# A change to a kernel

A Trainium2 kernel in raw Bass. Each change is traced through the code before it is run; then its result is given, and at the end why.

## The inputs

From the reference program:

~~~python
D_MODEL = 1024
BATCH = 1
SEQ = 256
DEPTH = 2
N_HEADS = 8
HEAD_DIM = 128
N_KV_HEADS = 2
Q_PER_KV = N_HEADS // N_KV_HEADS
ATTN_WIDTH = N_HEADS * HEAD_DIM
KV_WIDTH = N_KV_HEADS * HEAD_DIM
IDX_HEADS = 8
IDX_DIM = 64
TOPK_MAX = 256
Q_BLOCK = 128
ROPE_THETA = 500000.0
ROPE_FRACTION = 4
SSD_EXPAND = 2
SSD_INNER = SSD_EXPAND * D_MODEL
SSD_HEAD_DIM = 64
SSD_HEADS = SSD_INNER // SSD_HEAD_DIM
SSD_GROUPS = 4
SSD_HEADS_PER_GROUP = SSD_HEADS // SSD_GROUPS
SSD_STATE = 128
SSD_CONV = 4
SSD_CHUNK = 128
SSD_CONV_DIM = SSD_INNER + 2 * SSD_GROUPS * SSD_STATE
FFN_DIM = 2816
FFN_CONV = 3
NORM_EPS = 1e-6
IN_SPLITS = (ATTN_WIDTH, KV_WIDTH, KV_WIDTH, IDX_HEADS * IDX_DIM, IDX_DIM, IDX_HEADS,
             SSD_INNER, SSD_CONV_DIM, SSD_HEADS, D_MODEL, D_MODEL)
IN_COLS = (ATTN_WIDTH + 2 * KV_WIDTH + IDX_HEADS * IDX_DIM + IDX_DIM + IDX_HEADS
           + SSD_INNER + SSD_CONV_DIM + SSD_HEADS + 2 * D_MODEL)
GRID_W = 64
CTX_LEN = 256
HEAD_DIM_2 = 64
def setup_inputs(seed=0):
    out = dict(first_inputs(seed))
    for name, value in second_inputs(seed + 1).items():
        if name != "x":
            out[name + "_2"] = value
    return out
def setup_inputs(seed=0):
    import zlib
    import numpy as np
    out = dict(_drawn_inputs(seed))
    spreads = {}
    factors = {'ffn_conv_b': 2.752,
     'norm_mix_2': 2.781,
     'mla_q_norm_2': 5.552,
     'mla_kv_norm_2': 2.765,
     'gqa_q_norm_2': 8.0,
     'gqa_k_norm_2': 7.544,
     'na_rpb_2': 8.0,
     'moe_b_rg_2': 5.751,
     'moe_b_re_2': 5.723}
    for name, (base, spread) in spreads.items():
        noise = np.random.default_rng([zlib.crc32(name.encode()), seed]).standard_normal(out[name].shape)
        drawn = base * np.exp(spread * noise) if base else spread * noise
        out[name] = __import__('jax').numpy.asarray(drawn.astype(out[name].dtype))
    for name, factor in factors.items():
        out[name] = (out[name] * factor).astype(out[name].dtype)
    return out
~~~

## The kernel

This version passes the check below. Parts that the changes do not touch are left out, as marked.

~~~python
from contextlib import ExitStack
import numpy as np
import concourse.bass as bass
from concourse import mybir
F32 = mybir.dt.float32
U32 = mybir.dt.uint32
ALU = mybir.AluOpType
ACT = mybir.ActivationFunctionType
AX = mybir.AxisListType
P = 128
D = 1024
KD = D // P
SEQ = 256
TT = SEQ // P
# ... lines 15 to 17 left out
HEADS, HD, KVH = 8, 128, 2
IH, IDM = 8, 64
TOPK = min(256, SEQ // 4)
INNER, SHD, SHEADS, GROUPS, STATE = 2048, 64, 32, 4, 128
# ... lines 22 to 34 left out
HA, NOPE, ROPE, VA, QL, KVL = 8, 64, 32, 64, 384, 256
HB, KVB, HD2 = 8, 2, 64
HC = 16
NT2 = 4
GRID_W, WIN_R, WIN_C = 64, 8, 16
EXPERTS, EG, NGR, DE = 32, 8, 4, 512
CAP = 128
# ... lines 42 to 55 left out
PR = {}
# ... lines 57 to 92 left out
    rows = SEQ // GRID_W
# ... lines 94 to 101 left out
    where, cols, at = {}, [], 0
# ... lines 103 to 105 left out
        cols.append(np.ascontiguousarray(a, dtype=np.float32).reshape(P, w))
        at += w
    return np.concatenate(cols, 1), where
CONST, CONST_AT = shape_constants()
class Signal:
    def __init__(self, ctx, nc, name):
        self.sem = ctx.enter_context(nc.semaphore(name))
        self.name = name
        self.count = 0
    def mark(self, ins, by=1):
        self.count += by
        return (self, self.count)
class Buf:
    def __init__(self, t):
        self.t = t
        self.free = []
class Turn:
    def __init__(self, bufs):
        self.bufs = bufs
        self.n = 0
    def next(self):
        b = self.bufs[self.n % len(self.bufs)]
        self.n += 1
        return b
# ... lines 130 to 138 left out
def pipeline(parts, depth, aside=(), every=1):
# ... lines 140 to 152 left out
    for _ in aside:
        pass
RING = 5
class Core:
    def __init__(self, nc, ctx, A, name="", like=None, slots=None):
        self.nc, self.ctx, self.A = nc, ctx, A
# ... lines 159 to 163 left out
        self.plan, self.landings, self.taken, self.spread = [], {}, 0, []
        self.rest = []
        if like is None:
            self.waited, self.names = {}, [0]
            self.begin()
            self.slots = [ctx.enter_context(nc.sbuf_tensor(f"wslot{i}", [P, 4096], F32)) for i in range(RING)]
            self.banks = Turn([Buf(ctx.enter_context(nc.psum_tensor(f"bank{i}", [P, 512], F32))) for i in range(8)])
# ... lines 171 to 177 left out
    def sb(self, name, shape, dt=F32, ctx=None):
        self.names[0] += 1
        return (ctx or self.ctx).enter_context(self.nc.sbuf_tensor(f"{name}_{self.names[0]}", shape, dt))
    def turn(self, ctx, name, n, shape, dt=F32):
        return Turn([Buf(self.sb(f"{name}{i}", shape, dt, ctx)) for i in range(n)])
    def begin(self):
        self.stretch = self.nc.Block()
        self.block = self.stretch.__enter__()
# ... lines 186 to 193 left out
        at, shape = CONST_AT[name]
# ... lines 195 to 210 left out
        for due in self.due(eng, (sig, sig.count) if sig.count else None, *deps):
# ... lines 212 to 214 left out
        for _ in range(len(self.rest) if most is None else min(most, len(self.rest))):
# ... lines 216 to 220 left out
        marks = [(s, s.count) for s in [self.pe, self.dve, self.act, self.pool] + self.moved.bufs if s.count]
        self.settled = marks
        @self.block.tensor
        def _(e):
            for due in self.due(e, *marks):
                e.wait_ge(*due)
        @self.block.vector
        def _(e):
            for due in self.due(e, *marks):
                e.wait_ge(*due)
        @self.block.scalar
        def _(e):
            for due in self.due(e, *marks):
                e.wait_ge(*due)
        @self.block.gpsimd
        def _(e):
            for due in self.due(e, *marks):
                e.wait_ge(*due)
# ... lines 239 to 281 left out
        _, kc, n, _, _, _ = parts[0]
# ... lines 283 to 320 left out
    def tokens_out(self, tiles, xT, n_tiles, deps, use, cols=None):
        banks = [self.banks.next() for _ in range(n_tiles)]
        done = [None] * n_tiles
# ... lines 324 to 344 left out
    def features_out(self, key, xT, width, deps, use, extra=None):
        i, w, landed = self.take(key)
        kc, n = w.shape[1], w.shape[2]
        mark = None
# ... lines 349 to 364 left out
        junk, st = ctx_bufs
# ... lines 366 to 377 left out
        def _(v):
            for due in self.due(v, self.m1):
                v.wait_ge(*due)
            self.m2 = self.dve.mark(v.reciprocal(s.t[:, 2:3], s.t[:, 1:2]).then_inc(self.dve.sem, 1))
# ... lines 382 to 385 left out
        def _(v):
            for due in self.due(v, m, *deps):
                v.wait_ge(*due)
            self.m3 = self.dve.mark(v.tensor_scalar(dst, src, inv, None, ALU.mult).then_inc(self.dve.sem, 1))
        s.free = [self.m3]
# ... lines 391 to 403 left out
        b.free = [use(b.t, m)]
# ... lines 405 to 408 left out
            def _(act):
                for due in self.due(act, *deps):
                    act.wait_ge(*due)
                self.mc = self.act.mark(act.activation(dst, src, ACT.Copy).then_inc(self.act.sem, 1))
        else:
            @self.block.vector
            def _(v):
                for due in self.due(v, *deps):
                    v.wait_ge(*due)
                self.mc = self.dve.mark(v.tensor_copy(dst, src).then_inc(self.dve.sem, 1))
        return self.mc
    def rope(self, w, src, dst, cos, sin, interleaved, *deps):
        h, rot = src.shape[1], src.shape[2]
        a, b = w["ropea"].next(), w["ropeb"].next()
        at = a.t[:, 0:h * rot].rearrange("p (h r) -> p h r", h=h)
# ... lines 424 to 430 left out
        (s1, s2), (b1, b2), (n1, n2) = halves(src), halves(bt), halves(sinb)
        @self.block.vector
        def _(v):
            for due in self.due(v, *deps, *a.free, *b.free):
                v.wait_ge(*due)
            self.dve.mark(v.tensor_tensor(at, src, cosb, ALU.mult).then_inc(self.dve.sem, 1))
            self.dve.mark(v.tensor_tensor(b1, s2, n1, ALU.mult).then_inc(self.dve.sem, 1))
            for due in self.due(v, self.dve.mark(v.tensor_tensor(b2, s1, n2, ALU.mult).then_inc(self.dve.sem, 1))):
                v.wait_ge(*due)
# ... lines 440 to 451 stand in the diff
                pe.wait_ge(*due)
            self.ma = self.pe.mark(pe.matmul(b.t[:, 0:nk], q, k, start=True, stop=True).then_inc(self.pe.sem, 1))
        ready = self.ma
        b.free = None
        yield
        s, st = w["prob"].next(), w["stat"].next()
# ... lines 458 to 530 stand in the diff
        w["junk"] = K.turn(ctx, "junk", 1, [P, width])
    if rows:
        w["xn"] = K.turn(ctx, "xn", rows, [P, D])
# ... lines 534 to 536 left out
def plan_first(K, l):
    A = K.A
# ... lines 539 to 547 left out
        K.plan_tile(("ga", l, n), win, 0, KD, COL["ga"] + 512 * n, 512)
# ... lines 549 to 574 left out
def rows_to_hT(K, w, x, tiles, hT, scale_cols, shift_cols, deps):
    out = []
    for t in tiles:
        xn = w["xn"].next()
        m = K.norm_rows(w, x(t), xn.t[:, :], D, *deps, *xn.free)
        for h in range(2):
            def use(bank, mk):
                for j in range(4):
                    k = 4 * h + j
                    dst, src = hT[:, k, t * P:(t + 1) * P], bank[:, j * P:(j + 1) * P]
                    @K.block.vector
                    def _(v):
                        for due in K.due(v, mk, *deps):
                            v.wait_ge(*due)
                        if shift_cols is None:
                            K.mh = K.dve.mark(v.tensor_scalar(dst, src, scale_cols(k, t), None, ALU.mult).then_inc(K.dve.sem, 1))
# ... lines 591 to 597 left out
    return out
def first_attention(K, l, hT, hdeps, acc):
    block = K.block
# ... lines 601 to 608 stand in the diff
        vt = K.sb("vt", [P, TT, KVH * HD], ctx=ctx)
        qiT = K.sb("qiT", [P, IH // 2, SEQ], ctx=ctx)
        kiT = K.sb("kiT", [P, SEQ], ctx=ctx)
        wi = K.sb("wi", [P, TT, IH], ctx=ctx)
        score = K.sb("score", [P, TT, SEQ], ctx=ctx)
        left = K.sb("left", [P, TT, SEQ], ctx=ctx)
        top8 = K.sb("top8", [P, TT, 8], ctx=ctx)
        oT = K.sb("oT", [P, HEADS, SEQ], ctx=ctx)
        gate = K.sb("gate", [P, TT, D], ctx=ctx)
        relu = K.turn(ctx, "relu", 2, [P, SEQ])
        xT = lambda k, t: hT[:, k, t * P:(t + 1) * P]
        ready = []
        def rotated(heads, cos, sin, rot, width, put, extra=None):
            def use(t, bank, mk):
                b = tok.next()
                c = K.copy(1, b.t[:, 0:bank.shape[1]], bank, mk, *b.free)
                d3 = b.t[:, 0:heads * width].rearrange("p (h d) -> p h d", h=heads)[:, :, 0:rot]
                m = K.rope(w, d3, d3, K.c(cos)[:, t, :], K.c(sin)[:, t, :], False, mk, c)
                b.free = [put(t, b.t, m)]
# ... lines 628 to 638 stand in the diff
            return put
        def put_kv(t, rows, m):
            mv = K.copy(1, vt[:, t, :], rows[:, 256:512], m)
            def use(bank, mk):
                mm = K.copy(0, kT[:, :, t * P:(t + 1) * P], bank[:, 0:256].rearrange("p (h t) -> p h t", h=2), mk)
                ready.append(mm)
                return mm
            ready.append(mv)
            last = K.transposed([rows[:, h * P:(h + 1) * P] for h in range(2)], use, m)[0]
            put_kv.also = mv
            return last
        def use_kv(t, bank, mk):
# ... lines 651 to 654 left out
            last = put_kv(t, b.t, m)
# ... lines 656 to 658 left out
        def use_ki(t, bank, mk):
# ... lines 660 to 665 left out
            def use(bk, mk2):
                mm = K.copy(0, kiT[:, t * P:(t + 1) * P], bk[:, 0:P], mk2)
                scored.append(mm)
                return mm
            scored.append(c2)
# ... lines 671 to 678 stand in the diff
        for t in range(TT):
            for h in range(IH):
                b = K.banks.next()
                r = relu.next()
                p0 = 64 * (h % 2)
                @block.tensor
                def _(pe):
                    for due in K.due(pe, *scored, *b.free):
                        pe.wait_ge(*due)
                    K.mx = K.pe.mark(pe.matmul(b.t[:, 0:SEQ], qiT[p0:p0 + 64, h // 2, t * P:(t + 1) * P],
                                               kiT[p0:p0 + 64, :], start=True, stop=True).then_inc(K.pe.sem, 1))
                @block.scalar
                def _(act):
                    for due in K.due(act, K.mx, *r.free):
                        act.wait_ge(*due)
                    K.my = K.act.mark(act.activation(r.t[:, :], b.t[:, 0:SEQ], ACT.Relu).then_inc(K.act.sem, 1))
# ... lines 695 to 718 left out
        for r8 in range(TOPK // 8):
            for t in range(TT):
                src = score if r8 == 0 else left
                @block.vector
                def _(v):
# ... lines 724 to 727 left out
                    last[t] = K.dve.mark(v.match_replace(left[:, t, :], top8[:, t, :], src[:, t, :], TAKEN).then_inc(K.dve.sem, 1))
        for t in range(TT):
            @block.vector
            def _(v):
                for due in K.due(v, last[t]):
                    v.wait_ge(*due)
                m = K.dve.mark(v.tensor_scalar(score[:, t, :], left[:, t, :], TAKEN * 0.5, NEG, ALU.is_gt, ALU.mult).then_inc(K.dve.sem, 1))
# ... lines 735 to 751 stand in the diff
                def _(v):
                    for due in K.due(v, mk, gm[n, t]):
# ... lines 754 to 759 left out
def first_ssd(K, l, hT, hdeps, acc, cols, rows, silu_c, modrows):
    block = K.block
    with ExitStack() as ctx:
# ... lines 763 to 768 left out
        xT = lambda k, t: hT[:, k, t * P:(t + 1) * P]
# ... lines 770 to 808 left out
            def _(act):
                for due in K.due(act, K.mf, (K.dve, K.dve.count)):
                    act.wait_ge(*due)
                K.me = K.act.mark(act.activation(d(W3), d(CS), ACT.Ln).then_inc(K.act.sem, 1))
# ... lines 813 to 852 left out
            def _(v):
                for due in K.due(v, K.me):
                    v.wait_ge(*due)
                K.md = K.dve.mark(v.tensor_tensor(d(W2), d(W2), d(DTV), ALU.mult).then_inc(K.dve.sem, 1))
# ... lines 857 to 904 left out
        sets = Turn([Buf({n: K.sb(f"{n}{i}", shape, ctx=ctx) for n, shape in (
            ("xs", [P, TT, GW]), ("xdt", [P, TT, GW]), ("zs", [P, TT, GW]), ("brow", [P, STATE]), ("xdec", [P, GW]),
            ("cbT", [P, TT, P]))}) for i in range(2)])
# ... lines 908 to 943 left out
                        def _(v):
                            K.mv = K.dve.mark(v.tensor_tensor(hv(xdec[:, :]), hv(bank[:, :]), per_head(t, W2), ALU.mult).then_inc(K.dve.sem, 1))
# ... lines 946 to 955 left out
            def _(pe):
                for due in K.due(pe, K.mb, xm["dec"], *b.free):
                    pe.wait_ge(*due)
                K.mp = K.pe.mark(pe.matmul(b.t[:, :], brow[:, :], xdec[:, :], start=True, stop=True).then_inc(K.pe.sem, 1))
# ... lines 960 to 1084 left out
        pipeline([group(g) for g in range(GROUPS)], 2, beside())
# ... lines 1086 to 1100 left out
def project_residual(K, ctx, src, keys, x, use=None):
    sT = K.sb("mergedT", [P, KD, SEQ], ctx=ctx)
    ready = []
# ... lines 1104 to 1115 left out
            def _(v):
                for due in K.due(v, mk):
                    v.wait_ge(*due)
                K.mg = K.dve.mark(v.tensor_tensor(part, part, bank, ALU.add).then_inc(K.dve.sem, 1))
# ... lines 1120 to 1122 left out
    def __init__(self, K, l, ctx, silu_c, modrows):
        self.K, self.l, self.silu_c, self.modrows = K, l, silu_c, modrows
        self.acc = K.turn(ctx, "ada", 2, [P, 512])
        self.row = K.turn(ctx, "adarow", 1, [1, 512])
    def weigh(self, j):
        pending = []
        for _ in self.weighing(j, pending):
# ... lines 1130 to 1137 left out
        K = self.K
# ... lines 1139 to 1165 left out
        K = self.K
# ... lines 1167 to 1176 left out
            def _(g):
                src = K.A["b_ada_2"][self.l, 512 * j:512 * j + 512]
                K.mb = K.move(g, r.t[:, :], src.partition_broadcast(1), *r.free)
            @K.block.vector
            def _(v):
                for due in K.due(v, K.mp, K.mb):
                    v.wait_ge(*due)
                K.mv = K.dve.mark(v.tensor_tensor(r.t[:, :], b.t[0:1, :], r.t[:, :], ALU.add).then_inc(K.dve.sem, 1))
            b.free = [K.mv]
            @K.block.gpsimd
            def _(g):
                dst = self.modrows[self.l, j // 2, s:s + 1, 512 * (j % 2):512 * (j % 2) + 512]
                K.ms = K.move(g, dst, r.t[:, :], K.mv)
# ... lines 1190 to 1192 left out
    block = K.block
# ... lines 1194 to 1199 left out
        hdeps = rows_to_hT(K, w, lambda t: x[:, t, :], range(TT), hT, lambda k, t: cols("norm_ffn", k), None,
                           [(K.dve, K.dve.count)])
        done = []
# ... lines 1203 to 1207 left out
            def _(v):
                for due in K.due(v, *pd.free):
                    v.wait_ge(*due)
                K.ms = K.dve.mark(v.memset(pd.t[:, 0:FCONV - 1], 0.0).then_inc(K.dve.sem, 1))
# ... lines 1212 to 1267 left out
    A, block = K.A, K.block
    with ExitStack() as ctx:
        hT = K.sb("h1T", [P, KD, SEQ], ctx=ctx)
# ... lines 1271 to 1274 left out
        def _(g):
            K.pm = [K.move(g, colt[:, :], A["cols1"]), K.move(g, rowt[:, :], A["rows"].partition_broadcast(P))]
            K.pc = K.move(g, silu[:, :], A["cols2"][:, PD["c"]:PD["c"] + 2 * KD])
        @block.scalar
        def _(act):
            for due in K.due(act, K.pc):
                act.wait_ge(*due)
            K.ml = K.act.mark(act.activation(silu[:, :], silu[:, :], ACT.Silu).then_inc(K.act.sem, 1))
        silu_c = (silu, K.ml)
        deps = list(xdeps) + K.pm
# ... lines 1285 to 1302 left out
def plan_second(K, l):
    A = K.A
# ... lines 1305 to 1318 left out
            K.plan_tile(("na", n), A["na_w_in_2"][0], 0, KD, 512 * n, 512)
# ... lines 1320 to 1326 left out
    block = K.block
    rows = K.sb("modr", [2 * 2 * KD, P], ctx=tmp)
    shift, gain = both[:, 0], both[:, 1]
    @block.gpsimd
    def _(g):
        src = modrows[l, MSH1:MSC1 + 1].rearrange("j s (k p) -> (j s k) p", p=P)
        K.pm = K.move(g, rows[:, :], src, *K.settled)
# ... lines 1334 to 1350 left out
def add_gated(K, ctx, x_of, keys, xT, tiles, rows, deps):
    tmp = K.turn(ctx, "gated", 2, [P, 512])
    for n, key in enumerate(keys):
        def use(i, bank, mk):
# ... lines 1355 to 1358 left out
            def _(v):
                for due in K.due(v, mk, *tm.free, *deps):
                    v.wait_ge(*due)
                m = K.dve.mark(v.tensor_tensor(tm.t[:, :], bank, rows(t)[:, 512 * n:512 * n + 512], ALU.mult).then_inc(K.dve.sem, 1))
# ... lines 1363 to 1365 left out
            tm.free = [K.mg]
            return K.mg
        K.tokens_out([key], lambda k, i: xT(k, tiles[i]), len(tiles), deps, use)
# ... lines 1369 to 1385 stand in the diff
            def use(t, bank, mk):
                b = tok.next()
                c = K.copy(1, b.t[:, 0:bank.shape[1]], bank, mk, *b.free)
# ... lines 1389 to 1399 left out
                def put(bk, mk2):
# ... lines 1401 to 1408 left out
                    return K.mv
                b.free = [K.transposed([b.t[:, j * P:(j + 1) * P] for j in range(width // P)], put, m)[0], *extra]
                return c
# ... lines 1412 to 1423 stand in the diff
                b = tok.next()
                m = c = K.copy(1, b.t[:, :], bank, mk, *b.free)
# ... lines 1426 to 1432 stand in the diff
            def use_kv(t, bank, mk):
                b = tok.next()
                rows = b.t[:, :].rearrange("p (h d) -> p h d", h=4)
                src = bank.rearrange("p (h d) -> p h d", h=4)
                c = K.copy(1, rows[:, :, 0:NOPE], src[:, :, 0:NOPE], mk, *b.free)
# ... lines 1438 to 1464 stand in the diff
        kk = K.turn(ctx, "kk", 2, [P, 2, 2, HD2])
        qT = K.sb("qbT", [P, HB // 2, NT2 * P], ctx=ctx)
        kT = K.sb("kbT", [P, KVB, NT2 * P], ctx=ctx)
        vb = K.sb("vb", [P, NT2, KVB, HD2], ctx=ctx)
        xT = lambda k, t: hT[:, k, t * P:(t + 1) * P]
        ready = []
        state = {"free": []}
        def head_norm(rows, heads, norm, t, *deps):
# ... lines 1473 to 1475 left out
            def _(v):
                for due in K.due(v, *deps, *state["free"]):
                    v.wait_ge(*due)
                m = K.dve.mark(v.tensor_tensor(s3, rows, rows, ALU.mult).then_inc(K.dve.sem, 1))
# ... lines 1480 to 1483 left out
            def _(act):
                for due in K.due(act, K.mv):
                    act.wait_ge(*due)
                K.ml = K.act.mark(act.activation(sm[:, 8:8 + heads], sm[:, 0:heads], ACT.Sqrt, bias=K.eps[:, 0:1],
                                                 scale=1.0 / HD2).then_inc(K.act.sem, 1))
            @block.vector
            def _(v):
                for due in K.due(v, K.ml):
                    v.wait_ge(*due)
                m = K.dve.mark(v.reciprocal(sm[:, 0:heads], sm[:, 8:8 + heads]).then_inc(K.dve.sem, 1))
# ... lines 1494 to 1499 left out
                K.mv = K.dve.mark(v.tensor_tensor(
                    rows, rows, rowt[:, PR[norm]:PR[norm] + HD2].unsqueeze(1).broadcast_to([P, heads, HD2]), ALU.mult).then_inc(K.dve.sem, 1))
# ... lines 1502 to 1505 left out
            return m
        def use_q(t, bank, mk):
            b = tok.next()
# ... lines 1509 to 1517 stand in the diff
        def use_kv(t, bank, mk):
            b, kd = tok.next(), kk.next()
            c = K.copy(1, b.t[:, 0:256], bank, mk, *b.free)
# ... lines 1521 to 1525 left out
            def put(bk, mk2):
                mm = K.copy(0, kT[:, :, t * P:(t + 1) * P], bk[:, 0:256].rearrange("p (h t) -> p h t", h=2), mk2)
                ready.append(mm)
                return mm
            ready.append(mv)
            b.free = [m2, mv]
# ... lines 1532 to 1547 stand in the diff
    rows_n = SEQ // GRID_W
    span_c = 2 * WIN_C - 1
    K.windows = K.nc.dram_tensor("bias_windows", [GRID_W, HC, SPAN_R, GRID_W], F32).ap()
    @K.block.gpsimd
    def _(g):
        K.spread = []
# ... lines 1554 to 1556 left out
            K.spread.append(K.move(g, K.windows[c], src))
def neighbourhood_attention(K, hT, hdeps, oT):
    block = K.block
# ... lines 1560 to 1629 stand in the diff
    xg = K.turn(ctx, "xg", 3, [CAP, D])
    xgT = K.turn(ctx, "xgT", 2, [P, KD, CAP])
    gs = K.turn(ctx, "gs", 2, [P, DE // P, CAP])
# ... lines 1633 to 1645 left out
    def widen(b):
        x, mk = got[b]
        xt = xgT.next()
        per = 512 // CAP
        ready = []
# ... lines 1651 to 1665 left out
        x.free = [K.mp]
# ... lines 1667 to 1681 left out
        xt.free = [K.mp]
# ... lines 1683 to 1687 left out
        def _(act):
            for due in K.due(act, mg, *g_.free):
                act.wait_ge(*due)
            K.ml = K.act.mark(act.activation(flat(g_), bg.t[:, 0:n], ACT.Silu).then_inc(K.act.sem, 1))
        bg.free = [K.ml]
        @block.vector
        def _(v):
            for due in K.due(v, K.ml, mu, *a_.free):
                v.wait_ge(*due)
            K.mv = K.dve.mark(v.tensor_tensor(flat(a_), flat(g_), bu.t[:, 0:n], ALU.mult).then_inc(K.dve.sem, 1))
        bu.free = g_.free = [K.mv]
# ... lines 1699 to 1703 left out
        ms = []
# ... lines 1705 to 1718 left out
        a_.free = [K.mp]
        @block.gpsimd
        def _(g):
            y.free = [K.move(g, y_dram[b * CAP:(b + 1) * CAP, :], y.t[:, :], *ms)]
# ... lines 1723 to 1736 left out
        X = K.apart(ctx, f"further{l}", 3)
# ... lines 1738 to 1747 left out
        for bank in K.banks.bufs:
            bank.free = []
def moe(K, l, streams, hT, modrows, rowt, dram):
    block, A = K.block, K.A
# ... lines 1752 to 1827 left out
                def _(g):
                    hstored.append(K.move(g, h_dram[t * P:(t + 1) * P, :], xn.t[:, :], m))
# ... lines 1830 to 2027 left out
            def _(g):
                K.mt = K.move(g, tokidx[:, :], ids_dram.rearrange("(p n) a -> p (n a)", n=nb), *scattered)
# ... lines 2030 to 2040 left out
            def _(g):
                for _, s in streams:
                    gm.append(broadcast_row(g, gate[:, s, :], MG2, s, *K.settled))
# ... lines 2044 to 2073 left out
        row = K.sb("row", [P, D], ctx=ctx)
        @K.block.gpsimd
        def _(g):
            K.ms = K.move(g, row[:, :], row_src.partition_broadcast(P), *K.settled)
# ... lines 2078 to 2082 left out
            def _(v):
                for due in K.due(v, m, rm):
                    v.wait_ge(*due)
                K.mv = K.dve.mark(v.tensor_tensor(dst[:, t, :], xn.t[:, :], row[:, :], ALU.mult).then_inc(K.dve.sem, 1))
            xn.free = [K.mv]
        K.settle()
def second_block(K, x, modrows, out):
    A, block, nc = K.A, K.block, K.nc
    with ExitStack() as ctx:
        hT = K.sb("hT", [P, KD, NT2 * P], ctx=ctx)
# ... lines 2093 to 2096 left out
        def _(g):
            K.pm = [K.move(g, colt[:, :], A["cols2"]), K.move(g, rowt[:, :], A["rows"].partition_broadcast(P)),
                    K.move(g, xc[:, :, :], A["ctx_2"].rearrange("(t p) d -> p t d", p=P))]
# ... lines 2100 to 2106 left out
        for l in range(2):
# ... lines 2108 to 2137 left out
            dram = (nc.dram_tensor(f"slot_tokens{l}", [nb * CAP, 1], U32).ap(),
                    nc.dram_tensor(f"h_rows{l}", [blocks_of(l)[0] * P, D], F32).ap(),
# ... lines 2140 to 2143 left out
        def _(g):
            for due in K.due(g, K.move(g, out.rearrange("(t p) d -> p t d", p=P), x[:, :, :], *K.settled)):
                g.wait_ge(*due)
# ... lines 2147 to 2158 left out
    rows = [f(i[n]).reshape(-1) for n in ("ssd_dt_bias", "ssd_a_log", "ssd_d", "gqa_q_norm_2", "gqa_k_norm_2")]
# ... lines 2160 to 2174 left out
        K = Core(nc, ctx, A)
# ... lines 2176 to 2183 left out
        def _(g):
            K.pm = [K.move(g, K.const[:, :], A["constants"]),
                    K.move(g, x[:, :, :], A["x"].rearrange("(t p) d -> p t d", p=P))]
        @K.block.vector
        def _(v):
            K.pm.append(K.dve.mark(v.memset(K.eps[:, :], EPS).then_inc(K.dve.sem, 1)))
# ... lines 2190 to 2212 left out
~~~

## The check

Each version is built for the chip and then run in the instruction-level simulator with its race detector on. The run must end, and the outputs must be finite and agree with the reference within bounds. A version can fail by a data race, a semaphore race, a deadlock, NaN or inf, wrong values, a read of memory that it has not written, or a refusal by the build. The simulator fills memory that was never written with NaN and refuses most reads of bytes that still belong to an earlier tile.

## Change 1, to the kernel above

~~~diff
--- before.py
+++ after.py
@@ -440,12 +440,10 @@
             self.mr = self.dve.mark(v.tensor_tensor(dst, at, bt, ALU.add).then_inc(self.dve.sem, 1))
         a.free = b.free = [self.mr]
         return self.mr
-    def attend(self, w, q, k, values, nk, scale, bias, out, deps):
-        self_ = self
+    def attend(self, w, q, k, values, nk, bias, first, put, deps):
         b = self.banks.next()
         kt = nk // P
         dv = values[0].shape[1]
-        po = out.start_partition if not callable(out.start_partition) else out.start_partition()
         @self.block.tensor
         def _(pe):
             for due in self.due(pe, *deps, *b.free):
@@ -458,73 +456,90 @@
         st.free, stfree = [], st.free
         @self.block.vector
         def _(v):
-            for due in self.due(v, ready, *stfree, *s.free, *deps):
+            for due in self.due(v, ready, *stfree, *deps):
                 v.wait_ge(*due)
             if bias is not None:
-                m = self.dve.mark(v.scalar_tensor_tensor(out=s.t[:, 0:nk], in0=b.t[:, 0:nk], scalar=scale,
-                                                         in1=bias, op0=ALU.mult, op1=ALU.add).then_inc(self.dve.sem, 1))
-                b.free = [m]
-                for due in self.due(v, m):
-                    v.wait_ge(*due)
-                self.ma = self.dve.mark(v.tensor_reduce(st.t[:, 0:1], s.t[:, 0:nk], AX.X, ALU.max, negate=True).then_inc(self.dve.sem, 1))
-            else:
-                self.ma = self.dve.mark(v.tensor_reduce(st.t[:, 0:1], b.t[:, 0:nk], AX.X, ALU.max, negate=True).then_inc(self.dve.sem, 1))
-                if scale != 1.0:
-                    for due in self.due(v, self.ma):
-                        v.wait_ge(*due)
-                    self.ma = self.dve.mark(v.tensor_scalar(st.t[:, 0:1], st.t[:, 0:1], scale, None, ALU.mult).then_inc(self.dve.sem, 1))
+                for due in self.due(v, self.dve.mark(v.tensor_tensor(b.t[:, first:nk], b.t[:, first:nk], bias, ALU.add)
+                                                     .then_inc(self.dve.sem, 1))):
+                    v.wait_ge(*due)
+            self.ma = self.dve.mark(v.tensor_reduce(st.t[:, 0:1], b.t[:, 0:nk], AX.X, ALU.max, negate=True)
+                                    .then_inc(self.dve.sem, 1))
         top = self.ma
         @self.block.scalar
         def _(act):
             for due in self.due(act, top, *s.free):
                 act.wait_ge(*due)
-            src = s.t[:, 0:nk] if bias is not None else b.t[:, 0:nk]
-            self.ma = self.act.mark(act.activation(s.t[:, 0:nk], src, ACT.Exp, bias=st.t[:, 0:1],
-                                                   scale=1.0 if bias is not None else scale,
+            self.ma = self.act.mark(act.activation(s.t[:, 0:nk], b.t[:, 0:nk], ACT.Exp, bias=st.t[:, 0:1],
                                                    accum_out=st.t[:, 1:2]).then_inc(self.act.sem, 1))
-        if bias is None:
-            b.free = [self.ma]
+        b.free = [self.ma]
         exps = self.ma
         yield
-        @self.block.vector
-        def _(v):
-            for due in self.due(v, exps):
-                v.wait_ge(*due)
-            for due in self.due(v, self.dve.mark(v.reciprocal(st.t[:, 2:3], st.t[:, 1:2]).then_inc(self.dve.sem, 1))):
-                v.wait_ge(*due)
-            self.ma = self.dve.mark(v.tensor_scalar(s.t[:, 0:nk], s.t[:, 0:nk], st.t[:, 2:3], None, ALU.mult).then_inc(self.dve.sem, 1))
-        st.free = [self.ma]
+        yield
         b2 = self.banks.next()
-        probs = self.ma
         @self.block.tensor
         def _(pe):
-            for due in self.due(pe, probs, *b2.free):
+            for due in self.due(pe, exps, *b2.free):
                 pe.wait_ge(*due)
             for i in range(kt):
                 ins = pe.transpose(b2.t[:, i * P:(i + 1) * P], s.t[:, i * P:(i + 1) * P], self.ident)
             self.ma = self.pe.mark(ins.then_inc(self.pe.sem, 1))
         turned = s.free = [self.ma]
         b2.free = None
+        pt = w["probT"].next()
+        w["turns"] += 1
+        m = self.copy(w["turns"] % 2 if w["share"] == 2 else 1, pt.t[:, 0:nk], b2.t[:, 0:nk], *turned, *pt.free)
+        b2.free = [m]
+        @self.block.vector
+        def _(v):
+            for due in self.due(v, exps):
+                v.wait_ge(*due)
+            self.ma = self.dve.mark(v.reciprocal(st.t[:, 2:3], st.t[:, 1:2]).then_inc(self.dve.sem, 1))
+        inverse = self.ma
         yield
-        pt = w["probT"].next()
-        m = self.copy(1, pt.t[:, 0:nk], b2.t[:, 0:nk], *turned, *pt.free)
-        b2.free = [m]
+        yield
         b3 = self.banks.next()
         @self.block.tensor
         def _(pe):
             for due in self.due(pe, m, *b3.free):
                 pe.wait_ge(*due)
             for i in range(kt):
-                ins = pe.matmul(b3.t[po:po + dv, 0:P], values[i], pt.t[:, i * P:(i + 1) * P],
-                                start=(i == 0), stop=(i == kt - 1))
+                ins = pe.matmul(b3.t[:, 0:dv], pt.t[:, i * P:(i + 1) * P], values[i], start=(i == 0), stop=(i == kt - 1))
             self.ma = self.pe.mark(ins.then_inc(self.pe.sem, 1))
         pt.free = [self.ma]
         summed = self.ma
-        b3.free = None
+        row, dst = put.rows()
+        @self.block.vector
+        def _(v):
+            for due in self.due(v, summed, inverse, *row.free):
+                v.wait_ge(*due)
+            self.ma = self.dve.mark(v.tensor_scalar(dst, b3.t[:, 0:dv], st.t[:, 2:3], None, ALU.mult)
+                                    .then_inc(self.dve.sem, 1))
+        st.free = b3.free = [self.ma]
         yield
-        m = self.copy(0, out, b3.t[po:po + dv, 0:P], summed)
-        b3.free = [m]
-        w["done"].append(m)
+        put.finished(self.ma)
+class HeadRows:
+    def __init__(self, K, bufs, oT, first, t, per, width, done):
+        self.K, self.bufs, self.oT, self.first, self.t = K, bufs, oT, first, t
+        self.per, self.width, self.done = per, width, done
+        self.taken, self.marks, self.sets = 0, [], []
+    def rows(self):
+        if self.taken % self.per == 0:
+            self.sets.append(self.bufs.next())
+        at = self.width * (self.taken % self.per)
+        self.taken += 1
+        return self.sets[-1], self.sets[-1].t[:, at:at + self.width]
+    def finished(self, mark):
+        K = self.K
+        self.marks.append(mark)
+        if len(self.marks) % self.per:
+            return
+        row, n, t = self.sets.pop(0), self.per * self.width // P, self.t
+        at = self.first + (len(self.marks) // self.per - 1) * n
+        def use(bank, mk):
+            return K.copy(0, self.oT[:, at:at + n, t * P:(t + 1) * P], bank[:, 0:n * P].rearrange("p (h t) -> p h t", h=n), mk)
+        turned, copied = K.transposed([row.t[:, j * P:(j + 1) * P] for j in range(n)], use, *self.marks)
+        row.free = [turned]
+        self.done.append(copied)
 def work_buffers(K, ctx, width=D, rows=2):
     w = {"stat": K.turn(ctx, "stat", 12, [P, 4])}
     if width:
@@ -601,8 +616,10 @@
     with ExitStack() as ctx:
         w = work_buffers(K, ctx, 0, 0)
         w["ropea"], w["ropeb"] = (K.turn(ctx, n, 2, [P, 256]) for n in ("ropea", "ropeb"))
-        w["prob"] = K.turn(ctx, "prob", 6, [P, SEQ])
-        w["probT"] = K.turn(ctx, "probT", 5, [P, SEQ])
+        w["prob"] = K.turn(ctx, "prob", 5, [P, SEQ])
+        w["probT"] = K.turn(ctx, "probT", 4, [P, SEQ])
+        w["turns"], w["share"] = 0, 2
+        orow = K.turn(ctx, "orow", 2, [P, 4 * HD])
         tok = K.turn(ctx, "tok", 4, [P, 512])
         qT = K.sb("qT", [P, HEADS, SEQ], ctx=ctx)
         kT = K.sb("kT", [P, KVH, SEQ], ctx=ctx)
@@ -628,11 +645,17 @@
                 return c
             return use
         scored = []
-        def put_heads(dst, first, ready=ready):
+        def put_heads(dst, first, ready=ready, scale=1.0):
             def put(t, rows, m):
                 def use(bank, mk):
-                    mm = K.copy(0, dst[:, first:first + 4, t * P:(t + 1) * P],
-                                bank[:, 0:512].rearrange("p (h t) -> p h t", h=4), mk)
+                    @block.vector
+                    def _(v):
+                        for due in K.due(v, mk):
+                            v.wait_ge(*due)
+                        K.mc = K.dve.mark(v.tensor_scalar(dst[:, first:first + 4, t * P:(t + 1) * P],
+                                                          bank[:, 0:512].rearrange("p (h t) -> p h t", h=4), scale, None,
+                                                          ALU.mult).then_inc(K.dve.sem, 1))
+                    mm = K.mc
                     ready.append(mm)
                     return mm
                 return K.transposed([rows[:, h * P:(h + 1) * P] for h in range(4)], use, m)[0]
@@ -671,8 +694,7 @@
             b.free = [K.transposed([b.t[:, 0:128]], use, m2)[0]]
             return c2
         K.tokens_later(("kiwi", l), xT, TT, hdeps, use_ki)
-        qs = rotated(4, "cosa", "sina", HD // 4, HD, put_heads(qT, 0)), rotated(4, "cosa", "sina", HD // 4, HD,
-                                                                               put_heads(qT, 4))
+        qs = [rotated(4, "cosa", "sina", HD // 4, HD, put_heads(qT, 4 * n, ready, HD ** -0.5)) for n in range(2)]
         K.tokens_later(("q", l, 0), xT, TT, hdeps, qs[0])
         K.flush()
         last = [None, None]
@@ -735,17 +757,17 @@
                 for due in K.due(v, m):
                     v.wait_ge(*due)
                 last[t] = K.dve.mark(v.tensor_tensor(score[:, t, :], score[:, t, :], K.c("causal")[:, t, :], ALU.add).then_inc(K.dve.sem, 1))
-        w["done"] = []
+        attended = []
         jobs = []
-        for h in range(HEADS):
-            g = h // (HEADS // KVH)
-            for t in range(TT):
-                nk = (t + 1) * P
+        for t in range(TT):
+            nk = (t + 1) * P
+            rows = HeadRows(K, orow, oT, 0, t, 4, HD, attended)
+            for h in range(HEADS):
+                g = h // (HEADS // KVH)
                 jobs.append(K.attend(w, qT[:, h, t * P:(t + 1) * P], kT[:, g, 0:nk],
-                                     [vt[:, i, g * HD:(g + 1) * HD] for i in range(t + 1)], nk, HD ** -0.5,
-                                     score[:, t, 0:nk], oT[:, h, t * P:(t + 1) * P], [last[t], *ready]))
-        pipeline(jobs, 6, K.tokens_steps(("ga", l, 1), xT, TT, hdeps, use_gate(1)), 3)
-        attended = list(w["done"])
+                                     [vt[:, i, g * HD:(g + 1) * HD] for i in range(t + 1)], nk,
+                                     score[:, t, 0:nk], 0, rows, [last[t], *ready]))
+        pipeline(jobs, 7, K.tokens_steps(("ga", l, 1), xT, TT, hdeps, use_gate(1)), 3)
         for n in range(2):
             def use(t, bank, mk):
                 @block.vector
@@ -1369,17 +1391,17 @@
 def latent_attention(K, ctx0, hT, hdeps, oT, cols):
     block = K.block
     with ExitStack() as ctx:
-        w = work_buffers(K, ctx, 384, 0)
-        w["ropea"], w["ropeb"] = (K.turn(ctx, n, 1, [P, 128]) for n in ("ropea", "ropeb"))
-        w["prob"] = K.turn(ctx, "prob", 3, [P, 512])
-        w["probT"] = K.turn(ctx, "probT", 2, [P, 512])
-        tok = K.turn(ctx, "tok", 3, [P, 384])
-        cqT = K.sb("cqT", [P, QL // P, NT2 * P], ctx=ctx)
-        ckvT = K.sb("ckvT", [P, KVL // P, NT2 * P], ctx=ctx)
-        kr = K.sb("kr", [P, NT2, ROPE], ctx=ctx)
+        w = work_buffers(K, ctx, 0, 0)
         qT = K.sb("qaT", [NOPE + ROPE, HA, NT2 * P], ctx=ctx)
         kT = K.sb("kaT", [NOPE + ROPE, HA, NT2 * P], ctx=ctx)
         va = K.sb("va", [P, NT2, HA, VA], ctx=ctx)
+        early = ExitStack()
+        w["junk"] = K.turn(early, "junk", 1, [P, 384])
+        w["ropea"], w["ropeb"] = (K.turn(early, n, 1, [P, 128]) for n in ("ropea", "ropeb"))
+        tok = K.turn(early, "tok", 4, [P, 384])
+        cqT = K.sb("cqT", [P, QL // P, NT2 * P], ctx=early)
+        ckvT = K.sb("ckvT", [P, KVL // P, NT2 * P], ctx=early)
+        kr = K.sb("kr", [P, NT2, ROPE], ctx=early)
         xT = lambda k, t: hT[:, k, t * P:(t + 1) * P]
         ready, low = [], []
         def use_low(width, norm, dst):
@@ -1412,12 +1434,17 @@
             return use
         K.tokens_out([("cq",)], xT, NT2, hdeps, use_low(QL, "q_norm", cqT))
         K.tokens_out([("ckv",)], xT, NT2, hdeps, use_low(KVL, "kv_norm", ckvT))
-        def put_heads(dst, n, t, rows, *ms):
+        def put_heads(dst, n, t, rows, scale, *ms):
             def put(bank, mk):
-                mm = K.copy(1, dst[:, 4 * n:4 * n + 4, t * P:(t + 1) * P],
-                            bank[0:96, :].rearrange("p (h t) -> p h t", h=4), mk)
-                ready.append(mm)
-                return mm
+                @block.scalar
+                def _(act):
+                    for due in K.due(act, mk):
+                        act.wait_ge(*due)
+                    K.mc = K.act.mark(act.activation(dst[:, 4 * n:4 * n + 4, t * P:(t + 1) * P],
+                                                     bank[0:96, :].rearrange("p (h t) -> p h t", h=4), ACT.Copy, scale=scale)
+                                      .then_inc(K.act.sem, 1))
+                ready.append(K.mc)
+                return K.mc
             return K.transposed([rows[:, 96 * h:96 * h + 96] for h in range(4)], put, *ms)[0]
         for n in range(2):
             def use_q(t, bank, mk):
@@ -1426,7 +1453,7 @@
                 if t >= 2:
                     part = b.t[:, :].rearrange("p (h d) -> p h d", h=4)[:, :, NOPE:96]
                     m = K.rope(w, part, part, K.c("cos2a")[:, t - 2, :], K.c("sin2a")[:, t - 2, :], True, c)
-                b.free = [put_heads(qT, n, t, b.t, m)]
+                b.free = [put_heads(qT, n, t, b.t, (NOPE + ROPE) ** -0.5, m)]
                 return c
             K.tokens_out([("qup", n)], lambda k, t: cqT[:, k, t * P:(t + 1) * P], NT2, low, use_q)
         for n in range(2):
@@ -1438,27 +1465,35 @@
                 mv = K.copy(1, va[:, t, 4 * n:4 * n + 4, :], src[:, :, NOPE:P], mk)
                 m = K.copy(0, rows[:, :, NOPE:96], kr[:, t:t + 1, :].broadcast_to([P, 4, ROPE]), *low, *b.free)
                 ready.append(mv)
-                b.free = [put_heads(kT, n, t, b.t, m, c)]
+                b.free = [put_heads(kT, n, t, b.t, 1.0, m, c)]
                 return mv
             K.tokens_out([("kvup", n)], lambda k, t: ckvT[:, k, t * P:(t + 1) * P], NT2, low, use_kv)
-        w["done"] = []
+        early.close()
+        w["prob"] = K.turn(ctx, "prob", 4, [P, 512])
+        w["probT"] = K.turn(ctx, "probT", 3, [P, 512])
+        w["turns"], w["share"] = 0, 2
+        orow = K.turn(ctx, "orow", 2, [P, 4 * VA])
+        for b in w["prob"].bufs + w["probT"].bufs + orow.bufs:
+            b.free = [(K.pe, K.pe.count), (K.act, K.act.count), (K.dve, K.dve.count)]
+        done = []
         jobs = []
-        for h in range(HA):
-            for t in range(NT2):
-                nk = 256 if t < 2 else 512
-                p0 = 64 * (h % 2)
+        for t in range(NT2):
+            nk = 256 if t < 2 else 512
+            rows = HeadRows(K, orow, oT, 0, t, 4, VA, done)
+            for h in range(HA):
                 jobs.append(K.attend(w, qT[:, h, t * P:(t + 1) * P], kT[:, h, 0:nk],
-                                     [va[:, i, h, :] for i in range(nk // P)], nk, (NOPE + ROPE) ** -0.5, None,
-                                     oT[p0:p0 + 64, h // 2, t * P:(t + 1) * P], ready))
-        pipeline(jobs, 3)
+                                     [va[:, i, h, :] for i in range(nk // P)], nk, None, 0, rows, ready))
+        pipeline(jobs, 7)
         K.settle()
 def grouped_attention(K, hT, hdeps, oT, rowt):
     block = K.block
     with ExitStack() as ctx:
         w = work_buffers(K, ctx, 0, 0)
         w["ropea"], w["ropeb"] = (K.turn(ctx, n, 1, [P, 512]) for n in ("ropea", "ropeb"))
-        w["prob"] = K.turn(ctx, "prob", 3, [P, 512])
-        w["probT"] = K.turn(ctx, "probT", 2, [P, 512])
+        w["prob"] = K.turn(ctx, "prob", 4, [P, 512])
+        w["probT"] = K.turn(ctx, "probT", 3, [P, 512])
+        w["turns"], w["share"] = 0, 2
+        orow = K.turn(ctx, "orow", 2, [P, 4 * HD2])
         sq = K.sb("sq", [P, 512], ctx=ctx)
         sm = K.sb("sm", [P, 16], ctx=ctx)
         tok = K.turn(ctx, "tok", 3, [P, 512])
@@ -1509,9 +1544,14 @@
             c = K.copy(1, b.t[:, :], bank, mk, *b.free)
             m = head_norm(b.t[:, :].rearrange("p (h d) -> p h d", h=HB), HB, "gq_norm", t, c)
             def put(bk, mk2):
-                mm = K.copy(0, qT[:, :, t * P:(t + 1) * P], bk[:, :].rearrange("p (h t) -> p h t", h=4), mk2)
-                ready.append(mm)
-                return mm
+                @block.vector
+                def _(v):
+                    for due in K.due(v, mk2):
+                        v.wait_ge(*due)
+                    K.mc = K.dve.mark(v.tensor_scalar(qT[:, :, t * P:(t + 1) * P], bk[:, :].rearrange("p (h t) -> p h t", h=4),
+                                                      HD2 ** -0.5, None, ALU.mult).then_inc(K.dve.sem, 1))
+                ready.append(K.mc)
+                return K.mc
             b.free = [K.transposed([b.t[:, j * P:(j + 1) * P] for j in range(4)], put, m)[0]]
             return c
         K.tokens_out([("gq",)], xT, NT2, hdeps, use_q)
@@ -1532,16 +1572,16 @@
             kd.free = [K.transposed([kd.t[:, g, :, :].rearrange("p a d -> p (a d)") for g in range(2)], put, m2)[0]]
             return c
         K.tokens_out([("gkv",)], xT, NT2, hdeps, use_kv)
-        w["done"] = []
+        done = []
         jobs = []
-        for h in range(HB):
-            for t in range(NT2):
-                nk = 256 if t < 2 else 512
+        for t in range(NT2):
+            nk = 256 if t < 2 else 512
+            rows = HeadRows(K, orow, oT, 4, t, 4, HD2, done)
+            for h in range(HB):
                 p0, g = 64 * (h % 2), h // (HB // KVB)
                 jobs.append(K.attend(w, qT[p0:p0 + 64, h // 2, t * P:(t + 1) * P], kT[p0:p0 + 64, g, 0:nk],
-                                     [vb[:, i, g, :] for i in range(nk // P)], nk, HD2 ** -0.5, None,
-                                     oT[p0:p0 + 64, 4 + h // 2, t * P:(t + 1) * P], ready))
-        pipeline(jobs, 3)
+                                     [vb[:, i, g, :] for i in range(nk // P)], nk, None, 0, rows, ready))
+        pipeline(jobs, 7)
         K.settle()
 SPAN_R = 2 * (SEQ // GRID_W) - 1
 def spread_bias(K):
@@ -1560,70 +1600,87 @@
     rows_n = SEQ // GRID_W
     with ExitStack() as ctx:
         w = work_buffers(K, ctx, 0, 0)
-        w["prob"] = K.turn(ctx, "prob", 3, [P, 512])
-        w["probT"] = K.turn(ctx, "probT", 2, [P, 512])
-        tok = K.turn(ctx, "tok", 3, [P, 512])
-        bias = K.turn(ctx, "bias", 3, [P, TT, 512])
+        bias = K.turn(ctx, "bias", 2, [P, 4, TT, SEQ])
         qT = K.sb("qnT", [P, HC // 2, SEQ], ctx=ctx)
         kT = K.sb("knT", [P, HC // 2, NT2 * P], ctx=ctx)
         vn = K.sb("vn", [P, NT2, HC * HD2], ctx=ctx)
-        ready = []
-        for b in bias.bufs:
+        early = ExitStack()
+        tok = K.turn(early, "tok", 4, [P, 512])
+        ready, fetched = [], {}
+        def fetch(n):
+            b, marks = bias.next(), []
+            @block.gpsimd
+            def _(g):
+                for r in range(rows_n):
+                    q0 = GRID_W * (r % 2)
+                    for i in range(4):
+                        marks.append(K.move(g, b.t[q0:q0 + GRID_W, i, r // 2, :].rearrange("p (a b) -> p a b", a=rows_n),
+                                            K.windows[:, 4 * n + i, rows_n - 1 - r:2 * rows_n - 1 - r, :],
+                                            *b.free, *K.settled, *K.spread))
+            fetched[n] = b, marks
+        def add_window(n):
+            b, marks = fetched[n]
             @block.vector
             def _(v):
-                b.free = [K.dve.mark(v.memset(b.t[:, :, 0:SEQ], 0.0).then_inc(K.dve.sem, 1))]
-        def turned(dst, n):
+                for due in K.due(v, *marks):
+                    v.wait_ge(*due)
+                for i in range(4):
+                    K.mv = K.dve.mark(v.tensor_tensor(b.t[:, i, :, :], b.t[:, i, :, :], K.c("window"), ALU.add)
+                                      .then_inc(K.dve.sem, 1))
+            fetched[n] = b, [K.mv]
+        fetch(0)
+        fetch(1)
+        def turned(dst, n, scale):
             def use(i, bank, mk):
                 b = tok.next()
                 c = K.copy(1, b.t[:, :], bank, mk, *b.free)
                 def put(bk, mk2):
-                    mm = K.copy(0, dst[:, 4 * n:4 * n + 4, i * P:(i + 1) * P],
-                                bk[:, :].rearrange("p (h t) -> p h t", h=4), mk2)
-                    ready.append(mm)
-                    return mm
+                    @block.vector
+                    def _(v):
+                        for due in K.due(v, mk2):
+                            v.wait_ge(*due)
+                        K.mc = K.dve.mark(v.tensor_scalar(dst[:, 4 * n:4 * n + 4, i * P:(i + 1) * P],
+                                                          bk[:, :].rearrange("p (h t) -> p h t", h=4), scale, None,
+                                                          ALU.mult).then_inc(K.dve.sem, 1))
+                    ready.append(K.mc)
+                    return K.mc
                 b.free = [K.transposed([b.t[:, j * P:(j + 1) * P] for j in range(4)], put, c)[0]]
                 return c
             return use
         for n in range(2):
-            K.tokens_out([("na", n)], lambda k, t: hT[:, k, (t + 2) * P:(t + 3) * P], TT, hdeps, turned(qT, n))
+            K.tokens_out([("na", n)], lambda k, t: hT[:, k, (t + 2) * P:(t + 3) * P], TT, hdeps, turned(qT, n, HD2 ** -0.5))
         for n in range(2):
-            K.tokens_out([("na", 2 + n)], lambda k, t: hT[:, k, t * P:(t + 1) * P], NT2, hdeps, turned(kT, n))
+            add_window(n)
+            K.tokens_out([("na", 2 + n)], lambda k, t: hT[:, k, t * P:(t + 1) * P], NT2, hdeps, turned(kT, n, 1.0))
         for n in range(2):
             def use_v(t, bank, mk):
                 m = K.copy(1, vn[:, t, 512 * n:512 * n + 512], bank, mk)
                 ready.append(m)
                 return m
             K.tokens_out([("na", 4 + n)], lambda k, t: hT[:, k, t * P:(t + 1) * P], NT2, hdeps, use_v)
-        w["done"] = []
-        def head(h):
-            b = bias.next()
-            marks = []
-            @block.gpsimd
-            def _(g):
-                for r in range(rows_n):
-                    src = K.windows[:, h, rows_n - 1 - r:2 * rows_n - 1 - r, :]
-                    q0 = GRID_W * (r % 2)
-                    dst = b.t[q0:q0 + GRID_W, r // 2, SEQ:2 * SEQ].rearrange("p (a b) -> p a b", a=rows_n)
-                    marks.append(K.move(g, dst, src, *b.free, *K.spread))
-            @block.vector
-            def _(v):
-                for due in K.due(v, *marks):
-                    v.wait_ge(*due)
-                K.mv = K.dve.mark(v.tensor_tensor(b.t[:, :, SEQ:2 * SEQ], b.t[:, :, SEQ:2 * SEQ], K.c("window"), ALU.add).then_inc(K.dve.sem, 1))
-            m = K.mv
+        early.close()
+        w["prob"] = K.turn(ctx, "prob", 4, [P, 512])
+        w["probT"] = K.turn(ctx, "probT", 3, [P, 512])
+        w["turns"], w["share"] = 1, 1
+        orow = [K.turn(ctx, f"orow{t}_", 2, [P, 4 * HD2]) for t in range(TT)]
+        for b in w["prob"].bufs + w["probT"].bufs + orow[0].bufs + orow[1].bufs:
+            b.free = [(K.pe, K.pe.count), (K.act, K.act.count), (K.dve, K.dve.count)]
+        done = []
+        rows = [HeadRows(K, orow[t], oT, 0, t, 4, HD2, done) for t in range(TT)]
+        def head(h, t):
+            n, i = h // 4, h % 4
+            if t == 0 and i == 0 and n >= 2:
+                add_window(n)
+            b, added = fetched[n]
             p0 = 64 * (h % 2)
-            jobs = [K.attend(w, qT[p0:p0 + 64, h // 2, t * P:(t + 1) * P], kT[p0:p0 + 64, h // 2, :],
-                             [vn[:, i, h * HD2:(h + 1) * HD2] for i in range(NT2)], 512, HD2 ** -0.5, b.t[:, t, :],
-                             oT[p0:p0 + 64, h // 2, t * P:(t + 1) * P], [*ready, m]) for t in range(TT)]
-            while jobs:
-                for j in list(jobs):
-                    try:
-                        next(j)
-                    except StopIteration:
-                        jobs.remove(j)
-                yield
-            b.free = [(K.dve, K.dve.count)]
-        pipeline([head(h) for h in range(HC)], 2)
+            yield from K.attend(w, qT[p0:p0 + 64, h // 2, t * P:(t + 1) * P], kT[p0:p0 + 64, h // 2, :],
+                                [vn[:, k, h * HD2:(h + 1) * HD2] for k in range(NT2)], 512, b.t[:, i, t, :], SEQ,
+                                rows[t], [*ready, *added])
+            if t == TT - 1 and i == 3:
+                b.free = [(K.dve, K.dve.count)]
+                if n + 2 < HC // 4:
+                    fetch(n + 2)
+        pipeline([head(h, t) for n in range(HC // 4) for t in range(TT) for h in range(4 * n, 4 * n + 4)], 7)
         K.settle()
 def run_experts(K, ctx, l, blocks, tokidx, routed, h_dram, y_dram):
     block = K.block
~~~

### Trace

1. The diff in order.
 - `attend`: drops `scale` and `out`, adds `first` and `put`. The bias is added in place in bank `b`, exp writes `s`, the copy to `pt` moves beside the transposes, and P·V becomes [query, dv] in `b3`, scaled into `row`. There are two bare yields.
 - `HeadRows`: new; collects `per` heads, transposes them, copies to `oT`.
 - First attention: `prob` 5, `probT` 4, `orow` 2; q is pre-scaled on VectorE; jobs run t-outer, depth 7.
 - Latent: `early` stack closed before `prob`, `probT` and `orow`; q scaled on ScalarE.
 - Grouped: 4/3/2 buffers, q scaled.
 - Neighbourhood: `bias` becomes 2 × [P,4,TT,SEQ]; `fetch` and `add_window` per four heads; 32 jobs, depth 7.

2. Does the removal of `*s.free` from the vector wait lose an order? VectorE used to write `s`; now its two instructions touch only `b.t`, `st` and `bias`. The writer of `s` is the exp, behind `self.due(act, top, *s.free)`. Closed there.

3. Bank `b`. PE writes it; VectorE waits `ready`, adds, waits for that add's own mark, then reduces; ScalarE waits `top` and reads. `b.free = [self.ma]` is the exp, which follows both vector uses. The add has one PSUM input and one SBUF input, so the limit of one PSUM tensor input per VectorE instruction, stated in the Trainium skill's page "PSUM — Partial Sum Buffer", is kept. The output is fp32. Operands are legal.

4. `st`. Column 0 comes from the reduce, column 1 from the accumulator, column 2 from the reciprocal, which waits `exps`. The last tensor_scalar waits `summed, inverse`, where `inverse = self.ma` was captured right after the reciprocal. That explicit wait matters, since a scalar pointer from a preceding VectorE instruction can be stale without one. `st.free` is now set at the final scaling.

5. Buffer lifetimes. The six yields make segments 1 to 7. `pipeline`'s body is left out; one new job per round is assumed, and the bare yields make sense only so. `s` is taken in segment 2 and freed in 4: job j at rounds j+1 and j+3. With 4 slots job j+4 takes it at j+5, after `s.free` is set. `pt` runs from segment 4 (j+3) to 6 (j+5); with 3 slots job j+3 takes it at j+6. `st` lives j+1 to j+5, with 12 slots. For the last job the order is the same with fewer live jobs. Under this assumption no stale free list is read.

6. Can `b.free = None` be unpacked? It stands from segment 1 to segment 2 of the next round. Between them come at most a `HeadRows` transpose bank, a `b3`, a `b2` and the aside's banks. Without the aside that is 3 of a ring of 8. `b2` and `b3` get their lists within their own segment. The body of `tokens_steps` is left out; its two tile banks would make 5, still below 8.

7. `HeadRows` by hand, width 64, per 4. Jobs 0 to 3 take `at` = 0, 64, 128, 192 in one set; the fifth opens the second. At the fourth `finished`, n = 4·64/128 = 2 and `at = first + 0`; at the eighth, `first + 2`. One transposed 128-column block holds an even head on partitions 0 to 63 and an odd one on 64 to 127, the same place as the old `oT[p0:p0+64, h // 2, ...]`. Width 128 gives n = 4 and heads at 0 to 3, then 4 to 7. Grouped starts at 4 and ends at 7; neighbourhood has sixteen heads per t and reaches 7. The transposes wait on all marks; `row.free = [turned]`.
 Two row buffers: a set opened at round r is finished at r+4, and its slot is next taken at r+8. The unpacking of two values from `transposed` meets a return line that is left out; existing calls index `[0]` as a source's release.

8. P·V. `pt` block i is [keys, queries], `values[i]` is [keys, dv], so the output is [queries, dv] in `b3.t[:, 0:dv]`. The per-query reciprocal in `st.t[:, 2:3]` lies on the query partitions. Normalising after the product gives the same value.

9. Is the scale applied once? First attention: `HD ** -0.5` in `put_heads(qT, 4 * n, ready, HD ** -0.5)`; the default is 1.0 elsewhere. Latent: q gets `(NOPE + ROPE) ** -0.5`, k gets 1.0. Grouped: in `put`. Neighbourhood: q `HD2 ** -0.5`, k 1.0. Exp has no scale left, and bias is added to scaled products as before. Once each.

10. Latent `early.close()`. PE may still read `tok` and `cqT`; VectorE and ScalarE may still touch `tok` and `junk`. New slots in that space carry `[(K.pe, K.pe.count), (K.act, K.act.count), (K.dve, K.dve.count)]`, and each first writer unpacks them: exp through `*s.free`, the copy through `*pt.free`, the scaling through `*row.free`. No DMA into the early tiles is printed. Reads of `s` and `pt` cover `0:nk`, just written, so the 256-wide jobs read no old bytes.

11. Neighbourhood `fetch`. 4 rows × 4 heads = 16 moves of [64, 4, 64] fill the 128 partitions and both halves of `r // 2`. Rows 0 and 3 take window rows 3:7 and 0:4, within `SPAN_R` = 7. Moves wait `*b.free, *K.settled, *K.spread`; the wait on a signal's earlier count, `(sig, sig.count) if sig.count else None`, keeps one transfer per signal in flight, if that line is the move's as it appears.

12. Does `add_window` order all four adds? Each increments the vector semaphore; the kept mark is the count after the fourth, which only all of them reach. `attend` waits on it through `[*ready, *added]`. The dropped memset covered the context half, now untouched because the add starts at `first` = 256.

13. Refill. Group 0's last job is 7; it ends at round 13, after its segment-2 bias read, and sets `b.free = [(K.dve, K.dve.count)]` before `fetch(2)`. Job 16 starts at round 16 and finds `fetched[2]`. Group 1's job 15 ends at round 21, job 24 starts at 24. Buffers alternate 0, 1, 0, 1, matching n. All waits name marks already issued in program order, so no printed cycle exists.

14. Space per partition. Neighbourhood after close: bias 16, prob 8, probT 6, orow 4 = 34 KiB, against 28 before; grouped grows about 6, first attention about 2, latent shrinks. The overall total cannot be formed, because constants and several enclosing tiles are left out; the `K.apart(..., 3)` section shows a large allowance elsewhere without proving this one.

15. Weighing. No printed line gives a fault. The riskiest new access is the exp into `prob` bytes that `early` held; the `b.free` list over PE, ScalarE and VectorE, met by `*s.free`, closes it. The bias refill is closed by the vector count. What remains open is unseen: pipeline start order, `transposed`'s return, and about 6 KiB more space. The version is expected to pass.

Verdict before the run: it passes the check (chance of passing: 80 in 100).

### Result

The version failed with a data race.

~~~text
RaceCondition: Single-core race (core 0)
READ(orow0_49) without proper synchronization with prior op WRITE(orow0_49) which is DVE instruction #146, but this READ is only synchronized with DVE instructions through #145.
Prior Instruction I-1140 : DVE TensorScalarPtr wait:S[tensor_done]>=58 out=[dt.float32@orow0_49_set+256:[[512, 128], [1, 128]]] in=[dt.float32@bank1_set:[[512, 128], [1, 128]], dt.float32@stat2_26_set+2:[[4, 128], [1, 1]]] op0=AluOpType.mult reverse0=False op1=AluOpType.bypass reverse1=False apply_transpose=False is_tensor_scalar_addr=False is_scalar_tensor_tensor=False is_tensor_tensor_scan=False negate_second_output=False  update:S[vector_done]++1
Current Instruction I-1205 :  PE Matmult out=[dt.float32@bank7_set+256:[[512, 128], [1, 128]]] in=[dt.float32@const_1_set:[[2276, 128], [1, 128]], dt.float32@orow0_49_set+256:[[512, 128], [1, 128]]] start_tensor_calc=True stop_tensor_calc=True is_transpose=True tile_size=(128, 128) tile_position=(0, 0) 
  Fi
~~~

## Trying a fix

The PE transpose I-1205 reads `orow0_49` at +256, the third 128-wide head, without an order after I-1140, the `tensor_scalar` that wrote it as DVE instruction #146; the reader is ordered only through #145. The message is cut after "Fi". In `attend` that write sets `self.ma`, but a bare `yield` stands before `put.finished(self.ma)`. `self` is the `Core` that all jobs share, so other jobs' segments overwrite `self.ma` meanwhile. `HeadRows` therefore collects foreign marks, and `transposed` waits on those. Step 7's "The transposes wait on all marks" misses this. The repair can carry the job's own scaling mark over the yield, as `exps` and `inverse` already do. `attend` serves all four attentions, so one local cures every caller; no other printed line of it reads `self.ma` across a yield.

~~~diff
--- before.py
+++ after.py
@@ -515,7 +515,8 @@
             self.ma = self.dve.mark(v.tensor_scalar(dst, b3.t[:, 0:dv], st.t[:, 2:3], None, ALU.mult)
                                     .then_inc(self.dve.sem, 1))
-        st.free = b3.free = [self.ma]
+        scaled = self.ma
+        st.free = b3.free = [scaled]
         yield
-        put.finished(self.ma)
+        put.finished(scaled)
 class HeadRows:
     def __init__(self, K, bufs, oT, first, t, per, width, done):
~~~

With `scaled` local to each generator, the marks handed to `transposed` are those of the row's own writes, so PE waits for DVE instruction #146 and its siblings. No count, buffer or tile changes, and the awaited instructions already precede the transposes, so no cycle arises. The build got as far as a run, which eases the space question. A later race in the latent or neighbourhood part, hidden by this stop, remains the main risk. Chance of passing: 86 in 100.

The patched version passed the check.

The pass confirms that the marks handed to `HeadRows` were the fault; the patched version was not run on a chip. The patch cures it: each row's transposes now wait for that row's own scalings, and nothing of the change is given up. That other jobs run in between, and that `transposed` waits on the marks it receives, rests on left-out bodies; the pass bears this out without showing those lines.

## Why change 1 failed

A mark kept in a shared attribute is valid only until something writes that attribute again, and once the job yields another job may do so. The old `attend` copied after a `yield` from the local `summed` and appended the local `m`, so no stale mark could arise. The Trainium skill's architecture page says that engines synchronize only through semaphores and that unsynced access to the same memory is a real hazard; a chip could transpose stale row data (not run).

The trace in hindsight. Step 7 is where the trace went wrong: it counts slots and columns but never asks which marks `self.marks` holds.

Step 5's own schedule has up to seven jobs in flight, so other jobs run between segments 6 and 7. Step 4 came close, noting that `inverse = self.ma` was captured right after the reciprocal. `ready`, `top`, `exps` and `summed` are likewise taken before a `yield`; this one value was not, and the patched version takes it as `scaled`.

Step 15's "No printed line gives a fault" is false: the printed `put.finished(self.ma)` after the `yield` gives one. The recounts of rounds, slots and KiB figures in steps 5, 7, 13 and 14 hold, those of rounds under the start order that step 5 assumes, with one exception: in the neighbourhood part, which has two row buffers for each `t`, step 7's slot is next taken at r+16 and not at r+8, which is later and so harmless.

To carry over. Where generator jobs that share an object are interleaved, check every use of a shared attribute after a `yield`: where another job may write that attribute in between, a completion mark needed later must be stored before the `yield` in something of the job's own, such as a local, or be replaced after it by the current count of the same engine, as `b.free = [(K.dve, K.dve.count)]` does; otherwise a wait may name another job's instruction that does not cover the job's own.
